# A change to a kernel

A Trainium2 kernel in raw Bass. Each change is traced through the code before it is run; then its result is given, and at the end why.

## The inputs

From the reference program:

~~~python
D_MODEL = 1024
BATCH = 1
SEQ = 512
DEPTH = 2
HEAD_DIM = 64
RET_HEADS = 4
FOX_HEADS = 4
RWKV_HEADS = 4
RET_W = RET_HEADS * HEAD_DIM
FOX_W = FOX_HEADS * HEAD_DIM
RWKV_W = RWKV_HEADS * HEAD_DIM
RET_CHUNK = 128
FOX_BLOCK = 128
ROPE_BASE = 10000.0
DECAY_LORA = 64
AAA_LORA = 64
GATE_LORA = 128
N_BRANCH = 3
D_FF = -(-(8 * D_MODEL) // (3 * 256)) * 256
NORM_EPS = 1e-6
RET_GN_EPS = 1e-5
RWKV_GN_EPS = 64e-5
RET_COLS = 4 * RET_W
FOX_COLS = 3 * FOX_W + FOX_HEADS
RWKV_COLS = 3 * RWKV_W + DECAY_LORA + AAA_LORA + GATE_LORA
GATE_COLS = N_BRANCH * D_MODEL
IN_COLS = RET_COLS + FOX_COLS + RWKV_COLS + GATE_COLS
DEPTH_2 = 1
ATTN_GROUPS = ((128, 1), (512, 4), (2048, 16))
N_ATTN_GROUPS = 3
HEADS_PER_GROUP = 8
HEAD_DIM_A = 64
ATTN_GROUP_WIDTH = HEADS_PER_GROUP * HEAD_DIM_A
ATTN_QKV_WIDTH = N_ATTN_GROUPS * ATTN_GROUP_WIDTH
DN_HEADS = 8
DN_HEAD_DIM = 128
DN_WIDTH = DN_HEADS * DN_HEAD_DIM
CONV_WIDTH = 4
CHUNK = 64
N_EXPERT_GROUPS = 4
TOP_K = 2
EPS = 1e-6
def setup_inputs(seed=0):
    out = dict(first_inputs(seed))
    for name, value in second_inputs(seed + 1).items():
        if name != "x":
            out[name + "_2"] = value
    return out
def setup_inputs(seed=0):
    import zlib
    import numpy as np
    out = dict(_drawn_inputs(seed))
    spreads = {}
    factors = {'ret_gn': 3.438,
     'fox_q_norm': 5.379,
     'fox_k_norm': 4.541,
     'rwkv_k_k': 31.509,
     'rwkv_k_a': 3.261,
     'rwkv_gn': 3.997,
     'q_norm_2': 8.0,
     'k_norm_2': 8.0,
     'dn_out_norm_2': 11.366,
     'b_router_group_2': 23.037,
     'b_router_expert_2': 40.654,
     'norm_ple_2': 39.681,
     'norm_ffn_2': 3.813}
    for name, (base, spread) in spreads.items():
        noise = np.random.default_rng([zlib.crc32(name.encode()), seed]).standard_normal(out[name].shape)
        drawn = base * np.exp(spread * noise) if base else spread * noise
        out[name] = __import__('jax').numpy.asarray(drawn.astype(out[name].dtype))
    for name, factor in factors.items():
        out[name] = (out[name] * factor).astype(out[name].dtype)
    return out
~~~

## The kernel

This version passes the check below. Parts that the changes do not touch are left out, as marked.

~~~python
import numpy as np
from contextlib import ExitStack, contextmanager
import concourse.bass as bass
from concourse import mybir
F32 = mybir.dt.float32
F32R = mybir.dt.float32r
ACT = mybir.ActivationFunctionType
ALU = mybir.AluOpType
AX = mybir.AxisListType
P = 128
S = 512
NT = S // P
D = 1024
# ... lines 14 to 24 left out
BASE, FIRST_LEVEL, LEVELS = 16, 4, 7
# ... lines 26 to 99 left out
    at = dict(also) if also else {}
    n = 0
    for k in names:
        at[k] = sb[:, n:n + widths[k]]
        n += widths[k]
    for j, k in enumerate(SCALARS):
        at[k] = at["scalars"][:, j:j + 1]
# ... lines 107 to 110 left out
    at, n = {}, 0
    for k, w in widths.items():
        at[k] = (n, n + w)
# ... lines 114 to 124 left out
class Mark:
    def __init__(self, sems, name, total=0):
        self.sem, self.total, self.base = sems(name), total, 0
    def over(self, total):
        mark = Mark(lambda name: self.sem, None, total)
        mark.begin()
        return mark
    def begin(self):
        self.base = self.total
    def up(self, n=1):
        self.total += n
        return self.sem, n
    def at(self, n):
        return self.sem, self.base + n
# ... lines 139 to 147 left out
        self.dve, self.act, self.after = dve, act, after
# ... lines 149 to 154 left out
        self.first, self.used_up, self.free_at, self.before, self.due = None, 0, 0, None, None
# ... lines 156 to 160 left out
        self.nc, self.ps, self.raw = nc, ps, raw
# ... lines 162 to 194 left out
        segments, before, on_bank, on_slot = 0, [], {}, {}
# ... lines 196 to 213 left out
        self.before = before
# ... lines 215 to 229 left out
    def pe(self, t):
        self.run("pe", t)
# ... lines 232 to 245 left out
        nc, pe, ps = self.nc, self.nc.tensor, self.ps
# ... lines 247 to 319 left out
        self.nc, self.sems, self.ps, self.flow, self.base_chunk = nc, sems, ps, flow, base_chunk
        self.pe, self.v, self.a = nc.tensor, nc.vector, nc.scalar
        self.signals = {}
# ... lines 323 to 330 left out
    def at(self, name, chunk, shape, dt=F32):
        return self.nc.alloc_sbuf_tensor_at(name, [P, *shape], dt, offset=self.base_chunk + int(chunk * 2048))
# ... lines 333 to 335 left out
    nc, ps, flow, pe, v, a = k.nc, k.ps, k.flow, k.pe, k.v, k.a
# ... lines 337 to 382 left out
    nc, ps, flow, pe, v, a, const = k.nc, k.ps, k.flow, k.pe, k.v, k.a, k.const
# ... lines 384 to 470 left out
def fox(k, l, proj, t0, ticks):
    H = 4
    nc, ps, flow, pe, v, a, const = k.nc, k.ps, k.flow, k.pe, k.v, k.a, k.const
# ... lines 474 to 636 left out
    def scalar_part():
        flow.act(prep(0))
        a.wait_ge(*k.table_a.at(16 * (l + 1)))
# ... lines 640 to 656 left out
        for j in range(4):
            a.wait_ge(*qk_log.at(j + 1))
            nc.scalar.activation(rs[:, j, :], rs[:, j, :], ACT.Exp, scale=-0.5).then_inc(*rstd.up())
# ... lines 660 to 674 left out
        for h in range(H):
            a.wait_ge(*rows_made.at(h + 1))
            nc.scalar.activation(minus_c[:, h, :], ps[(4, 5, 0, 1)[h]][:, :], ACT.Copy, scale=-1.0).then_inc(*minus_made.up())
# ... lines 678 to 696 left out
def rwkv_inputs(k, l, at):
    nc, ps, flow, pe, v, a, const = k.nc, k.ps, k.flow, k.pe, k.v, k.a, k.const
# ... lines 699 to 707 left out
    turned, tokens, csums, copied, centred, exps, used, values, kept, ready2 = k.marks(
# ... lines 709 to 789 left out
    def scalar_part():
# ... lines 791 to 794 left out
        nc.scalar.activation(th[:, 1, :], mx[:, 7, :], ACT.Tanh, scale=0.5).then_inc(*squashed.up())
        flow.act(at(.2))
        a.wait_ge(*halved.at(1))
        for j in range(2):
            a.wait_ge(*made.at(2 * j + 2))
            nc.scalar.activation(lw[:, j, :], ps[j][:, :], ACT.Tanh, bias=w0[:, j:j + 1], scale=0.5).then_inc(*gates.up())
            nc.scalar.activation(ag[:, j, :], ps[2 + j][:, :], ACT.Tanh, bias=a0[:, j:j + 1], scale=0.5).then_inc(*gates.up())
# ... lines 802 to 809 left out
        for j in range(2):
            a.wait_ge(*log.at(j + 1))
            nc.scalar.activation(th[:, j, :], th[:, j, :], ACT.Exp, scale=-0.5, bias=const["ln_2_15"]).then_inc(*rstd.up())
        k.tables(EXP_TANH)
        for j in range(2):
            a.wait_ge(*turned.at(j + 1))
            nc.scalar.activation(lw_tok[:, j * NT:(j + 1) * NT, :], ps[4 + j][:, :].rearrange("p (t n) -> p t n", t=NT),
                                 ACT.Copy).then_inc(*tokens.up())
# ... lines 818 to 832 left out
        a.wait_ge(*used.at(3))
        nc.scalar.activation(th[:, :, :], cm[:, :, :], ACT.Exp, scale=-1.0).then_inc(*exps.up())
        a.wait_ge(*centred.at(2))
# ... lines 836 to 842 stand in the diff
                             stop=True).then_inc(*made.up())
            nc.tensor.matmul(ps[2 + j][:, :], lora[HD:P, j * P:(j + 1) * P], mx[HD:P, 6, :], start=True,
                             stop=True).then_inc(*made.up())
# ... lines 846 to 864 left out
        pe.wait_ge(*tokens.at(2))
# ... lines 866 to 882 left out
def rwkv_pairs(k, l, ready2, v_kept, at):
    nc, ps, flow, pe, v, a, const = k.nc, k.ps, k.flow, k.pe, k.v, k.a, k.const
# ... lines 885 to 887 left out
    turned, tokens, pairs, lows, masked, kept = k.marks("pr_turned", "pr_tokens", "pr_pairs", "pr_lows", "pr_masked", "pr_kept")
    def tensor_part():
# ... lines 890 to 892 left out
        for g, (src, _, j) in enumerate(turns):
            if g >= 2:
                pe.wait_ge(*tokens.at(g - 1))
# ... lines 896 to 900 left out
        for u0 in range(0, 16, 2):
# ... lines 902 to 911 left out
            if h0 == 0:
                if n == 0:
                    pe.wait_ge(*tokens.at(4))
# ... lines 915 to 930 left out
    def scalar_part():
        flow.act(at(0))
        for g, (_, dst, j) in enumerate(turns):
            a.wait_ge(*turned.at(g + 1))
            nc.scalar.activation(dst[:, :, j * P:(j + 1) * P], ps[4 + g % 2][:, :].rearrange("p (t n) -> p t n", t=NT),
                                 ACT.Copy).then_inc(*tokens.up())
# ... lines 937 to 950 left out
def base_inverse(k, low, spare, turned, lows_ready, dram, at):
    nc, flow, v, a = k.nc, k.flow, k.v, k.a
    given, solved, term = (spare[:, m * 256:m * 256 + BASE * BASE] for m in range(3))
# ... lines 954 to 956 left out
    def scalar_part():
# ... lines 958 to 967 left out
        a.dma_start(dram["blocks_back"].rearrange("b u i j -> (b u) (i j)"), solved).then_inc(*lanes_left.up(16))
# ... lines 969 to 973 left out
    def vector_part():
# ... lines 975 to 978 left out
        nc.vector.memset(solved[:, 0:BASE * BASE:BASE + 1], 1.0).then_inc(*cleared.up())
# ... lines 980 to 1004 left out
def rwkv_inverse(k, masked, lows_kept, dram, at):
    nc, ps, flow, pe, v, a, const = k.nc, k.ps, k.flow, k.pe, k.v, k.a, k.const
# ... lines 1007 to 1011 left out
    inverse, turned, turned_kept, below, times, kept, update, update_t, stored, corner = k.marks(
# ... lines 1013 to 1025 left out
    def then(i, l, part=0):
        return at(0.6 + 0.4 * (i * (LV - L0 + 1) + (l - L0 + 1 if l else 0) + part) / ((LV - L0 + 1) * SETS))
    def tensor_part():
        for i in range(SETS):
            flow.pe(then(i, 0))
            for c in range(2):
                pe.wait_ge(*inverse.at(IN * i + c + 1))
                if i:
                    pe.wait_ge(*corner.at(2 * i))
# ... lines 1035 to 1067 left out
    def vector_part():
# ... lines 1069 to 1072 left out
        for i in range(SETS):
            flow.dve(then(i, 0))
            for c in range(2):
                if i:
                    v.wait_ge(*update_t.at(2 * i))
                    v.wait_ge(*stored.at(2 * i))
# ... lines 1079 to 1092 left out
    def scalar_part():
        for i in range(SETS):
# ... lines 1095 to 1108 left out
            for c in range(2):
                a.wait_ge(*turned_kept.at(IN * i + IN - 2 + c + 1))
                nc.scalar.activation(mine(g_all, i, c), TT[c][:, :, :], ACT.Copy).then_inc(*stored.up())
# ... lines 1112 to 1123 left out
def rwkv_scan(k, l, corner, at, norm):
    nc, ps, flow, pe, v, a, const = k.nc, k.ps, k.flow, k.pe, k.v, k.a, k.const
    ar, g_all, b_tok, k_tok, v_tok, z, u0, u1, fz, y = (k.ar, k.g_all, k.b_tok, k.k_tok, k.rw_v_tok, k.z, k.u0, k.u1, k.fz, k.y_rwkv)
    state, rhs, rhs_kept, solved, solved_kept, updates, outputs, added = k.marks(
# ... lines 1128 to 1219 left out
    at = k.at
# ... lines 1221 to 1235 left out
    k.sq, k.part = at("sq", 27, (2, S)), at("part", 29, (S,))
# ... lines 1237 to 1260 left out
def norm_steps(k, n, gain):
    nc, pe, v, a = k.nc, k.pe, k.v, k.a
    sq, part = (k.sq, k.part) if n < 5 else (k.sq_end, k.part_end)
# ... lines 1264 to 1269 left out
    def vector_part(c):
        if c == 1:
            v.wait_ge(*k.squares.at(8 * n + 2))
            nc.vector.tensor_tensor(part[:, :], sq[:, 0, :], sq[:, 1, :], ALU.add).then_inc(*k.parts.up())
        if c >= 2:
            v.wait_ge(*k.squares.at(8 * n + c + 1))
            v.wait_ge(*k.parts.at(7 * n + c - 1))
            nc.vector.tensor_tensor(part[:, :], part[:, :], sq[:, c % 2, :], ALU.add).then_inc(*k.parts.up())
# ... lines 1278 to 1280 left out
    def sum_part(pe):
        pe.wait_ge(*k.parts.at(7 * n + 7))
        nc.tensor.matmul(k.ps[0][:, :], k.const["ones"], part[:, :], start=True, stop=True).then_inc(*k.sums.up())
    def root_part(a, m):
# ... lines 1285 to 1287 left out
        nc.scalar.activation(k.root[:, :], k.root[:, :], ACT.Exp, scale=-0.5).then_inc(*k.roots.up())
# ... lines 1289 to 1293 left out
def mixer_units(k, l, dram):
    nc, flow, v, a = k.nc, k.flow, k.v, k.a
# ... lines 1296 to 1298 left out
    for c in range(22):
# ... lines 1300 to 1305 left out
        def more_tables(a, m):
            a.wait_ge(flow.products, flow.units[m].done)
            a.dma_start(k.table_a_sb[:, :], dram["tables_1a"]).then_inc(*k.table_a.up(16))
# ... lines 1309 to 1315 left out
def branch_units(k, l, b, dram):
    nc, flow, v, a = k.nc, k.flow, k.v, k.a
    operand = normed(k, 2 * l)
    for i0 in range(0, DC, 2):
# ... lines 1320 to 1322 left out
        for q in range(2):
            def scale(v, m, q=q):
                return nc.vector.tensor_tensor(k.sgf[:, q, :], k.ps[flow.units[m].bank][:, :], k.root[:, :], ALU.mult)
            def squash(a, m, q=q):
                k.tables(EXP_TANH)
                a.wait_ge(*flow.emptied_by(m))
                nc.scalar.activation(k.sgf[:, q, :], k.sgf[:, q, :], ACT.Tanh, scale=0.5).then_inc(*k.squashed.up())
            gates.append(flow.unit((6 if b < 2 else 4) + q, [(pieces[q], c * P) for c in range(DC)], operand(False),
                                   [(1, scale)], [(2, squash)]))
        for q in range(2):
# ... lines 1333 to 1343 left out
            def heads(a, m, i=i):
                a.wait_ge(*k.added.at(l * 2 * DC + DC + i + 1))
                nc.scalar.activation(k.mh[:, i, :], k.acc[:, i, :], ACT.Copy, scale=0.5).then_inc(*k.merged_heads.up())
# ... lines 1347 to 1355 left out
    nc, flow = k.nc, k.flow
# ... lines 1357 to 1360 left out
        def add(v, m, c=c):
# ... lines 1362 to 1374 left out
def feed_forward_units(k, l, dram):
    nc, flow = k.nc, k.flow
# ... lines 1377 to 1379 left out
    for f in range(FC):
        q = f % 2
        def scale(v, m, f=f, q=q):
            if f == 0:
                v.wait_ge(*k.roots.at(n + 1))
            return nc.vector.tensor_tensor(k.ff_gate[:, q, :], k.ps[flow.units[m].bank][:, :], k.root[:, :], ALU.mult)
        def squash(a, m, q=q):
            k.tables(EXP_TANH)
            a.wait_ge(*flow.emptied_by(m))
            nc.scalar.activation(k.sgf[:, q, :], k.ff_gate[:, q, :], ACT.Tanh, scale=0.5).then_inc(*k.ff_squashed.up())
# ... lines 1390 to 1396 left out
        def heads(a, m, f=f, q=q):
            a.wait_ge(*k.ff_done.at(l * FC + f + 1))
            nc.scalar.activation(k.ff_head[:, f, :], k.ff_up[:, q, :], ACT.Copy, scale=0.5).then_inc(*k.ff_heads.up())
# ... lines 1400 to 1403 left out
        gate, up = flow.piece(dram["w_gate_up"][l, 2 * f]), flow.piece(dram["w_gate_up"][l, 2 * f + 1])
# ... lines 1405 to 1410 left out
    def more_tables(a, m):
        a.wait_ge(flow.products, flow.units[m].done)
        for dst, src in ((k.w_beta, "w_beta"), (k.table_2a_sb, "tables_2a"), (k.table_2b_sb, "tables_2b"), (k.level_sb, "level_t")):
            a.dma_start(dst[:, :], dram[src]).then_inc(*k.table_2.up(16))
# ... lines 1415 to 1419 left out
PART = 4
# ... lines 1421 to 1439 left out
def second_memory(k, widths):
    at = k.at
# ... lines 1442 to 1472 left out
    k.state, k.r0, k.vn = at("state", 40, (PART, P)), at("r0", 41, (PART, P)), at("vn", 42, (PART, P))
# ... lines 1474 to 1482 left out
    nc, flow = k.nc, k.flow
# ... lines 1484 to 1501 left out
def conv_units(k, hf, dram):
    nc, flow, v, a = k.nc, k.flow, k.v, k.a
    operand = normed(k, 4)
    out = []
    for q in range(3):
        for c in range(PART):
            n, chunk = len(out), q * DN + hf * PART + c
            seen = hf * 12 + n
            p = flow.piece(dram["w_in_2"][CONV_UNIT + chunk])
            dst, tap, b = k.x[hf][q][:, c, :], k.param_2("conv")[:, 4 * chunk:4 * chunk + 4], n % 2
            def keep(v, m, b=b):
                return nc.vector.tensor_tensor(k.pad[:, b, 3:S + 3], k.ps[flow.units[m].bank][:, :], k.root[:, :], ALU.mult)
            def last_tap(a, m, b=b, dst=dst, tap=tap):
                a.wait_ge(*flow.emptied_by(m))
                nc.scalar.activation(dst, k.pad[:, b, 3:S + 3], ACT.Copy, scale=tap[:, 3:4]).then_inc(*k.tapped.up())
# ... lines 1517 to 1523 left out
            def squash(a, m, b=b, dst=dst, seen=seen):
                k.tables(EXP_TANH)
                a.wait_ge(*k.convolved.at(seen + 1))
                nc.scalar.activation(k.sgf2[:, b, :], dst, ACT.Tanh, scale=0.5).then_inc(*k.conv_squashed.up())
            def silu(v, m, b=b, dst=dst, seen=seen):
                v.wait_ge(*k.conv_squashed.at(seen + 1))
                nc.vector.scalar_tensor_tensor(dst, k.sgf2[:, b, :], 1.0, dst, ALU.add, ALU.mult).then_inc(*k.conv_done.up())
# ... lines 1531 to 1533 left out
def path_units(k, b, dram):
    nc, flow = k.nc, k.flow
    operand = normed(k, 4)
    depth, head, rest, split = ((4, k.ah, k.ar_rest, k.attn_split), (8, k.dh, k.dr, k.dn_split))[b]
    for i0 in range(0, DC, 2):
# ... lines 1539 to 1545 stand in the diff
                a.wait_ge(*flow.emptied_by(m))
                nc.scalar.activation(k.sgf2[:, q, :], k.sgf2[:, q, :], ACT.Tanh, scale=0.5).then_inc(*k.squashed_2.up())
            flow.unit(6 + q if b == 0 else 4 + q, [(pieces[q], c * P) for c in range(DC)], operand(False), [(1, scale)], [(2, squash)])
        for q in range(2):
            i = i0 + q
# ... lines 1551 to 1559 left out
            def heads(a, m, i=i):
                a.wait_ge(*k.added_2.at(i + 1))
                nc.scalar.activation(k.mh_2[:, i, :], k.acc_2[:, i, :], ACT.Copy, scale=0.5).then_inc(*k.merged_heads_2.up())
# ... lines 1563 to 1569 left out
def z_units(k, dram):
    nc, flow, v, a = k.nc, k.flow, k.v, k.a
    operand = normed(k, 4)
    for c in range(DC):
        p, q = flow.piece(dram["w_in_2"][Z_UNIT + c]), c % 2
        o = k.x[c // PART][0][:, c % PART, :]
        def keep(v, m, q=q):
            return nc.vector.tensor_tensor(k.zt[:, q, :], k.ps[flow.units[m].bank][:, :], k.root[:, :], ALU.mult)
        def squash(a, m, q=q):
            k.tables(EXP_TANH)
            a.wait_ge(*flow.emptied_by(m))
            nc.scalar.activation(k.sgf2[:, q, :], k.zt[:, q, :], ACT.Tanh, scale=0.5).then_inc(*k.z_squashed.up())
        def gate(v, m, c=c, q=q, o=o):
            v.wait_ge(*k.z_squashed.at(c + 1))
            k.dve_chain(nc.vector.scalar_tensor_tensor(k.zt[:, q, :], k.sgf2[:, q, :], 1.0, k.zt[:, q, :], ALU.add, ALU.mult))
            v.wait_ge(*k.out_normed.at(c + 1))
            nc.vector.tensor_tensor(k.zt[:, q, :], k.zt[:, q, :], o, ALU.mult).then_inc(*k.z_gated.up())
        def heads(a, m, c=c, q=q):
            a.wait_ge(*k.z_gated.at(c + 1))
            nc.scalar.activation(k.dh[:, c, :], k.zt[:, q, :], ACT.Copy, scale=0.5).then_inc(*k.z_heads.up())
# ... lines 1590 to 1595 left out
def unit_norm(k, chunks, sums, scale, done, at, after=None, beside=None):
    nc, ps, flow, pe, v, a = k.nc, k.ps, k.flow, k.pe, k.v, k.a
# ... lines 1598 to 1610 left out
    def scalar_part():
        k.tables(LN_EXP)
        def root(j):
            k.tables(LN_EXP)
            a.wait_ge(*log.at(j + 1))
            nc.scalar.activation(rs[:, j % roots, :], rs[:, j % roots, :], ACT.Exp, scale=-0.5).then_inc(*rstd.up())
# ... lines 1617 to 1626 left out
        for j in range(n):
# ... lines 1628 to 1632 left out
            nc.scalar.activation(rs[:, j % roots, :], ps[j % 4][:, :], ACT.Ln, bias=k.const["eps6"], scale=scale).then_inc(*log.up())
# ... lines 1634 to 1652 left out
def window_group(k, g, at_norm, at, beside=None, weights=None):
    nc, ps, flow, pe, v, a, const = k.nc, k.ps, k.flow, k.pe, k.v, k.a, k.const_2
# ... lines 1655 to 1861 left out
class Mixing:
# ... lines 1863 to 1866 left out
    def first_vector_part(self, last_exps):
# ... lines 1868 to 1871 left out
        over = low.unsqueeze(2).to_broadcast([P, 4, 3, 8])
# ... lines 1873 to 1887 left out
    nc, ps, flow, pe, v, a, const = k.nc, k.ps, k.flow, k.pe, k.v, k.a, k.const_2
# ... lines 1889 to 1961 left out
        k, nc, ps, pe, const = self.k, self.k.nc, self.k.ps, self.k.pe, self.k.const_2
# ... lines 1963 to 1992 left out
            nc.tensor.matmul(ps[4][:, U:2 * U], const["ones"], self.flat(k.g), start=True, stop=True).then_inc(*self.sums.up())
    def vector_step(self, j):
        k, nc, ps, v = self.k, self.k.nc, self.k.ps, self.k.v
# ... lines 1996 to 2051 left out
def delta_pairs(k, hf, at):
    nc, ps, flow, pe, v, a, const = k.nc, k.ps, k.flow, k.pe, k.v, k.a, k.const_2
    q, kk, vv = k.x[hf]
    dl, er, kb = k.dl, k.er, k.kb
    rows, betas, keys, queries, tokens, scaled, centred, decays, row_exps, lowered, attn, used, kept = k.marks(
# ... lines 2057 to 2108 left out
    def vector_part():
        v.wait_ge(*k.dn_normed.at(hf * 8 + 8))
        v.wait_ge(*k.gates_ready.at(2))
        for h in range(PART):
# ... lines 2113 to 2124 left out
            v.wait_ge(*tokens.at(2 * h + 1))
            nc.vector.tensor_tensor(mine(k.k_tail, h), ps[4][:, :].rearrange("p (n t) -> p n t", n=NT), wide(k.tail, h),
                                    ALU.mult).then_inc(*kept.up())
            v.wait_ge(*tokens.at(2 * h + 2))
# ... lines 2129 to 2135 left out
            nc.vector.tensor_tensor(mine(k.low_t, h), ps[3][:, :].rearrange("p (n t) -> p n t", n=NT),
                                    dl[:, h % 2, :].rearrange("p (n t) -> p n t", n=NT), ALU.mult).then_inc(*lowered.up())
# ... lines 2138 to 2152 left out
def delta_inverse(k, lowered, dram, at):
    nc, ps, flow, pe, v, a, const = k.nc, k.ps, k.flow, k.pe, k.v, k.a, k.const_2
# ... lines 2155 to 2158 left out
    inverse, first_t, turned, turned_kept, below, times, kept, update, update_t, stored, corner = k.marks(
# ... lines 2160 to 2172 left out
    def then(i, l, part=0):
        return at(0.5 + 0.5 * (i * (LV - L0 + 1) + (l - L0 + 1 if l else 0) + part) / ((LV - L0 + 1) * SETS))
    def tensor_part():
        for i in range(SETS):
            flow.pe(then(i, 0))
            for c in range(2):
                pe.wait_ge(*first_t.at(2 * i + c + 1))
                if i:
                    pe.wait_ge(*corner.at(2 * i))
# ... lines 2182 to 2217 left out
    def vector_part():
# ... lines 2219 to 2222 left out
        for i in range(SETS):
            flow.dve(then(i, 0))
            for c in range(2):
                if i:
                    v.wait_ge(*update_t.at(2 * i))
                    v.wait_ge(*stored.at(2 * i))
# ... lines 2229 to 2242 left out
    def scalar_part():
        for i in range(SETS):
# ... lines 2245 to 2258 left out
            for c in range(2):
                a.wait_ge(*turned_kept.at(IN * i + IN - 2 + c + 1))
                nc.scalar.activation(mine(k.low_t, i, c), TT[c][:, :, :], ACT.Copy).then_inc(*stored.up())
            for c in range(2):
                a.wait_ge(*stored.at(2 * i + c + 1))
                a.wait_ge(*update_t.at(2 * i + c + 1))
                nc.scalar.activation(mine(k.low_t, i, c)[0:H, :, H:P],
                                     BT[c][0:H, 0:4 * H].rearrange("p (u n) -> p u n", u=4), ACT.Copy).then_inc(*corner.up())
# ... lines 2267 to 2272 left out
def delta_scan(k, hf, corner, at):
    nc, ps, flow, pe, v, a, const = k.nc, k.ps, k.flow, k.pe, k.v, k.a, k.const_2
    q, kk, vv = k.x[hf]
    state, r0, vn = k.state, k.r0, k.vn
    ready, read, used, rhs, solved, kept, outputs, updates, out_kept = k.marks(
# ... lines 2278 to 2282 left out
    def tensor_part():
        flow.pe(at(0))
        pe.wait_ge(*corner.at(4))
        for n in range(NT):
# ... lines 2287 to 2292 left out
            if n >= 2:
                pe.wait_ge(*out_kept.at(n - 1))
# ... lines 2295 to 2302 left out
            last.then_inc(*solved.up())
# ... lines 2304 to 2313 left out
    def vector_part():
        flow.dve(at(0))
        v.wait_ge(*corner.at(4))
        nc.vector.memset(state[:, :, :], 0.0).then_inc(*ready.up())
        hs = slice(hf * PART, (hf + 1) * PART)
        for n in range(NT):
            flow.dve(at((n + .1) / NT))
            v.wait_ge(*read.at(n + 1))
            k.dve_chain(nc.vector.tensor_tensor(r0[:, :, :], half(ps[0]), k.mbeg[:, n, hs].unsqueeze(2).to_broadcast([P, PART, P]),
                                                ALU.mult))
            nc.vector.tensor_tensor(r0[:, :, :], r0[:, :, :], vv[:, :, n * P:(n + 1) * P], ALU.add).then_inc(*rhs.up())
            if n < NT - 1:
                v.wait_ge(*used.at(n + 1))
                k.dve_chain(nc.vector.tensor_tensor(state[:, :, :], state[:, :, :],
                                                    k.g_end[:, n, hs].unsqueeze(2).to_broadcast([P, PART, P]), ALU.mult))
# ... lines 2329 to 2332 left out
    def scalar_part():
        flow.act(at(0))
        for n in range(NT):
            flow.act(at((n + .4) / NT))
            a.wait_ge(*solved.at(n + 1))
# ... lines 2338 to 2342 left out
            nc.scalar.activation(q[:, :, n * P:(n + 1) * P], half(ps[2 + n % 2]), ACT.Copy).then_inc(*out_kept.up())
# ... lines 2344 to 2347 left out
    return out_kept
def mixer_2_units(k, dram):
    k.win_unit = [window_units(k, g, dram) for g in range(3)]
    k.conv_unit = [conv_units(k, hf, dram) for hf in range(2)]
# ... lines 2352 to 2354 left out
def mixer_2(k, dram):
    nc, flow, v = k.nc, k.flow, k.v
# ... lines 2357 to 2361 left out
    def part(t0, t1, f0, f1):
        return lambda done: t0 + (t1 - t0) * (f0 + (f1 - f0) * done)
    to(ends[0])
    v.wait_ge(*k.table_2.at(64))
    k.pe.wait_ge(*k.table_2.at(64))
    k.a.wait_ge(*k.table_2.at(64))
    k.dve_chain(nc.vector.tensor_scalar(k.gain8_2[:, :], k.param_2("q_norm"), HD ** -0.5, None, ALU.mult))
    nc.vector.memset(k.pad[:, :, 0:3], 0.0)
    k.beta_split, = k.marks("dg_split")
# ... lines 2371 to 2373 left out
    window_group(k, 0, part(ends[0], ends[1], 0, .2), part(ends[0], ends[1], .2, 1))
    gates = DeltaGates(k)
    window_group(k, 1, part(ends[1], ends[2], 0, .25), part(ends[1], ends[2], .25, 1), beside=gates)
    gates.last_scalar_part()
    mixing = Mixing(k)
    window_group(k, 2, part(ends[2], ends[3], 0, .12), part(ends[2], ends[3], .12, .7), weights=mixing)
    window_mix(k, mixing, gates, part(ends[2], ends[3], .7, 1))
    for hf in range(2):
# ... lines 2382 to 2394 stand in the diff
EXPERTS, TILES, RING = 4, 7, 9
LATE = {
    "router_heads": "sc_solved_kept", "router_rests": "fox_squared", "x_gained": "rw_tokens", "tokens_kept": "rw_copied",
# ... lines 2398 to 2404 left out
def third_memory(k, sems):
    at, flow = k.at, k.flow
# ... lines 2407 to 2409 left out
    k.picked = [at(f"picked_{n}", c, (D,)) for n, c in enumerate((17, 19))]
    k.tile_head = [at(f"tile_head_{n}", c, (DC, P), F32R) for n, c in enumerate((21, 23))]
    k.tile_rest = [at(f"tile_rest_{n}", c, (DC, P), F32R) for n, c in enumerate((25, 44))]
# ... lines 2413 to 2419 stand in the diff
    k.glu = [at(f"glu_{n}", c, (256,)) for n, c in enumerate((72, 72.5))]
    k.w_router = [at(f"w_router_{n}", 72 + n * 160 / 512, (160,), dt) for n, dt in enumerate((F32, F32R, F32R))]
    k.route_table = at("route_table", 73, (152,))
# ... lines 2423 to 2431 left out
    k.top, k.t1, k.t2, k.pg, k.w1, k.w2 = (small(n, (NT, 1)) for n in ("top", "t1", "t2", "pg", "w1", "w2"))
    k.sums_to, k.rank, k.over, k.times_over, k.slot, k.tile_of = (
        small("sums_to", (5, 4)), small("rank", (NT, 1)), small("over", (NT, 1)), small("times_over", (NT, 1)),
# ... lines 2435 to 2439 left out
    k.tile_is, k.token_is = small("tile_is", (NT, TILES)), small("token_is", (NT, TILES))
    k.scales, k.scales_is, k.slot_w = small("scales", (NT, 5)), small("scales_is", (NT, TILES * 5)), small("slot_w", (TILES * 5,))
    k.indices, k.positions, k.groups = small("indices", (TILES,), U32), small("positions", (NT,), U32), small("groups", (3,), U32)
    k.p_raw, k.p_head, k.p_rest = at("p_raw", 19, (2 * S,)), at("p_head", 23, (2, S), F32R), at("p_rest", 44, (2, S), F32R)
# ... lines 2444 to 2450 stand in the diff
def route_constants():
    t = np.zeros((P, 152), np.float32)
    t[:, 0:P] = np.arange(1, P + 1)
# ... lines 2454 to 2459 left out
def token_units(k, c, dram):
    nc, flow, b = k.nc, k.flow, 2 + c % 2
    def turn(pe, m):
# ... lines 2463 to 2472 left out
        pe.wait_ge(*k.late["x_gained"].at(c + 1))
        for t in range(NT):
            last = nc.tensor.transpose(k.ps[b][:, t * P:(t + 1) * P], k.x_gain[c % 2][:, t * P:(t + 1) * P], k.const["ident"])
# ... lines 2476 to 2488 stand in the diff
    k.token_unit.append(flow.unit(None, [], None, [(.2, rows)] if c == DC - 1 else [], [(.5, store)], turns=turn, free=[], ticks=2))
def route_units(k):
    nc, flow = k.nc, k.flow
# ... lines 2492 to 2506 left out
    def token_sums(pe, m):
        pe.wait_ge(*k.parts.at(7 * 5 + 7))
        for t in range(NT):
            last = nc.tensor.matmul(k.ps[1][:, t:t + 1], k.part_end[:, t * P:(t + 1) * P], k.const["ones"][:, 0:1], start=True, stop=True)
        return last
    def token_root(a, m):
        k.tables(LN_EXP)
        a.wait_ge(*done(m))
        k.act_chain(nc.scalar.activation(k.root_tok[:, :], k.ps[1][:, 0:NT], ACT.Ln, scale=1.0 / D, bias=k.const["eps6"]))
        nc.scalar.activation(k.root_tok[:, :], k.root_tok[:, :], ACT.Exp, scale=-0.5).then_inc(*k.roots.up())
    flow.unit(None, [], None, [], [(.3, token_root)], turns=token_sums, free=[], ticks=1)
# ... lines 2518 to 2537 left out
    flow.unit(None, [], None, [(.1, group_of)], turns=logits_turn, free=[], ticks=1)
    def flat(x):
        return x.rearrange("p t n -> p (t n)")
    def counts_turn(pe, m):
        pe.wait_ge(*k.late["moe_counts"].at(1))
        nc.tensor.matmul(k.ps[5][:, 0:16], k.const_2["upto"], flat(k.eq[:, :, :]), start=True, stop=False)
        nc.tensor.matmul(k.ps[5][:, 0:16], k.const["ones"], flat(k.sums_to[:, 0:4, :]), start=False, stop=True)
        return nc.tensor.matmul(k.ps[5][:, 16:20], k.const["ones"], k.sums_to[:, 4, :], start=True, stop=True)
    def ranks(v, m):
# ... lines 2547 to 2552 left out
        nc.vector.tensor_scalar(k.over[:, :, :], k.rank[:, :, :], 128.5, None, ALU.is_ge)
# ... lines 2554 to 2572 left out
    flow.unit(None, [], None, [(.1, ranks)], turns=counts_turn, free=[], ticks=2)
# ... lines 2574 to 2581 left out
    def first_weights(v, m):
# ... lines 2583 to 2591 left out
        nc.vector.tensor_tensor(k.w2[:, :, :], k.t2[:, :, :], k.t1[:, :, :], ALU.subtract).then_inc(*k.late["moe_gap"].up())
# ... lines 2593 to 2628 left out
    nc, flow = k.nc, k.flow
# ... lines 2630 to 2639 left out
    nc, flow, n = k.nc, k.flow, 2 * j + half
# ... lines 2641 to 2662 left out
    flow = k.flow
# ... lines 2664 to 2677 left out
def expert_up(k, i, dram):
    nc, flow = k.nc, k.flow
# ... lines 2680 to 2686 left out
    def squash(a, m):
# ... lines 2688 to 2693 left out
        nc.scalar.activation(k.glu_th[q][:, :], k.ps[bank][:, 0:256], ACT.Tanh, scale=w[:, 0:1]).then_inc(*k.late["glu_squashed"].up())
# ... lines 2695 to 2702 left out
    nc, flow, q = k.nc, k.flow, i % 2
# ... lines 2704 to 2717 left out
    flow.unit(None, [], None, [(.5, rests)], [(.4, heads)], turns=turn, free=[], ticks=1)
def expert_down(k, i, dram):
    nc, flow = k.nc, k.flow
# ... lines 2721 to 2732 left out
    def p_heads(a, m):
        a.wait_ge(*k.router_landed.at(48))
# ... lines 2735 to 2766 left out
def ple_units(k, dram):
    nc, flow, v, a = k.nc, k.flow, k.v, k.a
# ... lines 2769 to 2788 left out
        def add(v, m, c=c):
# ... lines 2790 to 2796 left out
    for c0 in range(0, DC, 2):
        pieces = load(dram["ple_gate"][c0 // 2])
        for q in range(2):
            c = c0 + q
            def scale(v, m, c=c, q=q):
                if c == 0:
                    v.wait_ge(*k.roots.at(7))
                return nc.vector.tensor_tensor(k.sgf_end[:, q, :], k.ps[4 + c % 4][:, :], k.root[:, :], ALU.mult)
            def squash(a, m, q=q):
                k.tables(EXP_TANH)
                a.wait_ge(*flow.emptied_by(m))
                nc.scalar.activation(k.sgf_end[:, q, :], k.sgf_end[:, q, :], ACT.Tanh, scale=0.5).then_inc(*k.late["ple_squashed"].up())
# ... lines 2809 to 2814 left out
            flow.unit(4 + c % 4, [(pieces[q], r * P) for r in range(DC)], operand(first),
                      [({0: 9, 1: 2}.get(c, 1), scale), ({0: 11, 1: 5}.get(c, 3), gated)],
                      [(1, root_part), (10, squash)] if first else [({1: 4}.get(c, 2), squash)],
                      after=sum_part if first else None)
def end_units(k, sems, dram):
    nc, flow, v, a = k.nc, k.flow, k.v, k.a
    third_memory(k, sems)
# ... lines 2822 to 2830 left out
    flow.block(k.w_router[0][:, :], dram["w_router"], k.router_landed, first=after_z)
    router_landed = k.router_landed.at(16)
    def merged(first):
        return lambda t: (k.mh_2[:, t, :], k.mr_2[:, t, :], k.merged_rests_2.at(t + 1) if first else None)
    def gained(a, m, c):
        if c >= 2:
            a.wait_ge(flow.products, flow.units[k.token_unit[c - 2]].done)
        nc.scalar.activation(k.x_gain[c % 2][:, :], k.xT[:, c, :], ACT.Copy, scale=k.param_2("norm_ffn")[:, c:c + 1]).then_inc(
            *k.late["x_gained"].up())
        if c == 0:
            a.wait_ge(*router_landed)
# ... lines 2842 to 2853 left out
    k.late_landed = [m.over(m.total) for m in k.x_landed] + [Mark(sems, "late_landed_4")] + [
        m.over(m.total) for m in flow.landed]
    def after_paths(sp):
        sp.wait_ge(*k.added_2.at(DC))
    flow.block(k.route_table[:, :], dram["route_table"], k.router_landed, first=after_paths)
    k.route_landed = k.router_landed.at(32)
# ... lines 2860 to 2866 left out
def gathers(k, dram):
    nc, flow, g = k.nc, k.flow, k.nc.gpsimd
    h_rows, y_rows = dram["h_rows"], dram["y_rows"]
    def pick(j):
        if j >= 2:
            g.wait_ge(flow.products, flow.units[k.tile_unit[j - 2]].done)
        nc.gpsimd.indirect_dma_start(
# ... lines 2874 to 2880 stand in the diff
    for j in range(TILES):
        if j + 2 < TILES:
            pick(j + 2)
# ... lines 2884 to 2891 left out
def store_out(k, dram):
    sp, stored = k.nc.sync, k.stored[0]
    for c in range(DC):
        sp.wait_ge(*k.late["ple_done"].at(c + 1))
        sp.dma_start(dram["out"][c * P:(c + 1) * P, :], k.xT[:, c, :]).then_inc(*stored.up(16))
    sp.wait_ge(stored.sem, stored.total)
def stream(nc, sems, ps, dram, xT, act, widths, base, base_chunk, pk_2):
    raw, w_head, w_rest = (nc.alloc_sbuf_tensor_at(n, [P, m, 1024], dt, offset=base_chunk + c * 2048)
                           for n, m, dt, c in (("flow_raw", RAW_SLOTS, F32, 0), ("flow_head", 2, F32R, 8), ("flow_rest", 2, F32R, 12)))
    flow = Flow(nc, sems, ps, raw, w_head, w_rest)
    k = First(nc, sems, ps, flow, base_chunk)
# ... lines 2903 to 2909 left out
    k.const_2 = constant_views(k.table_2a_sb, TABLES_2A, widths, constant_views(k.table_2b_sb, TABLES_2B, widths, base))
    k.const_2["level_t"] = k.level_sb[:, :]
    k.split = [Mark(sems, f"split_{b}") for b in range(3)]
    (k.h_heads, k.h_rests, k.squares, k.parts, k.sums, k.roots, k.squashed, k.added, k.merged_heads, k.merged_rests,
     k.ff_squashed, k.ff_done, k.ff_heads, k.ff_rests, k.table_a, k.loaded) = (Mark(sems, n) for n in (
         "h_heads", "h_rests", "norm_squares", "norm_parts", "norm_sums", "norm_roots", "gates_squashed", "paths_added",
         "merged_heads", "merged_rests", "ff_squashed", "ff_done", "ff_heads", "ff_rests", "table_a_landed", "params_landed"))
    k.first_landed = Mark(sems, "first_params_landed")
    (k.tapped, k.convolved, k.conv_squashed, k.conv_done, k.squashed_2, k.added_2, k.merged_heads_2, k.merged_rests_2, k.z_squashed,
     k.z_gated, k.z_heads, k.attn_split, k.dn_split, k.table_2, k.qk_done, k.win_done, k.gates_ready, k.dn_normed, k.out_normed) = (
        Mark(sems, n) for n in (
            "conv_tapped", "conv_convolved", "conv_squashed", "conv_done", "gates_squashed_2", "paths_added_2", "merged_heads_2",
            "merged_rests_2", "z_squashed", "z_gated", "z_heads", "attn_split", "dn_split", "table_2_landed", "qk_done",
            "win_done", "gates_ready", "dn_normed", "out_normed"))
    k.x_landed = [Mark(sems, f"x_landed_{m}", 16) for m in range(4)]
# ... lines 2925 to 2933 left out
    end_units(k, sems, dram)
# ... lines 2935 to 2938 left out
    for dst, src in ((k.pk[:, :, :], dram["params_1"]), (base["all"], dram["tables_0"])):
        nc.scalar.dma_start(dst, src).then_inc(*k.first_landed.up(16))
    forgets = Mark(sems, "forget_weights")
    scalar_part, vector_part, _, _ = norm_steps(k, 0, k.param(0, "mix_norm"))
    k.tables(EXP_TANH)
    k.a.wait_ge(*k.first_landed.at(32))
    k.v.wait_ge(*k.first_landed.at(32))
    k.pe.wait_ge(*k.first_landed.at(32))
# ... lines 2947 to 2953 left out
    for dst, src in ((k.table_b_sb[:, :], dram["tables_1b"]), (k.lora[:, :, :], dram["lora_1"]), (pk_2, dram["params_2"])):
        nc.scalar.dma_start(dst, src).then_inc(*k.loaded.up(16))
    nc.scalar.dma_start(k.table_a_sb[:, :], dram["tables_1a"]).then_inc(*k.table_a.up(16))
# ... lines 2957 to 2962 left out
    for to, eng in ((flow.pe, k.pe), (flow.dve, k.v), (flow.act, k.a)):
        to(k.times[0][0] + 2)
        eng.wait_ge(*k.loaded.at(48))
    for l in range(LAYERS):
# ... lines 2967 to 2971 left out
        def part(f0, f1):
            return lambda done: whole(f0 + (f1 - f0) * done)
# ... lines 2974 to 2979 left out
        corner = rwkv_inverse(k, masked, lows, dram, part(.58, .8))
# ... lines 2981 to 2989 left out
def program(nc, dram, widths):
    with ExitStack() as ctx:
        ps = [ctx.enter_context(nc.psum_tensor(f"bank{b}", [P, S], F32)) for b in range(8)]
# ... lines 2993 to 2997 left out
        with ExitStack() as signals:
            held = []
            def sems(name):
                held.append(signals.enter_context(nc.semaphore(name)))
                return held[-1]
            stream(nc, sems, ps, dram, xT, (head, rest), widths, base, -(-nc.sbuf_base // 64) * 64, pk_2[:, :])
# ... lines 3004 to 3008 left out
def kernel(**inputs):
# ... lines 3010 to 3065 left out
    dram = {k: nc.dram_tensor(f"in_{k}", v.shape, F32, kind="ExternalInput").ap() for k, v in arrays.items()}
    dram["out"] = nc.dram_tensor("out", (D, S), F32, kind="ExternalOutput").ap()
    for name in ("blocks", "blocks_back"):
        dram[name] = nc.dram_tensor(name, (P // BASE, BASE, BASE, BASE), F32, kind="Internal").ap()
    dram["h_rows"] = nc.dram_tensor("h_rows", (S, D), F32, kind="Internal").ap()
    dram["y_rows"] = nc.dram_tensor("y_rows", (TILES * P, D), F32, kind="Internal").ap()
# ... lines 3072 to 3074 left out
~~~

## The check

Each version is built for the chip and then run in the instruction-level simulator with its race detector on. The run must end, and the outputs must be finite and agree with the reference within bounds. A version can fail by a data race, a semaphore race, a deadlock, NaN or inf, wrong values, a read of memory that it has not written, or a refusal by the build. The simulator fills memory that was never written with NaN and refuses most reads of bytes that still belong to an earlier tile.

## Change 1, to the kernel above

~~~diff
--- before.py
+++ after.py
@@ -836,7 +836,7 @@
         nc.scalar.activation(lw[:, :, :], lw[:, :, :], ACT.Exp).then_inc(*exps.up())
         flow.act(at(1))
     def tensor_part():
-        flow.pe(at(.1))
+        flow.pe(at(.19))
         pe.wait_ge(*squashed.at(1))
         for j in range(2):
             nc.tensor.matmul(ps[j][:, :], lora[0:HD, j * P:(j + 1) * P], th[0:HD, 0, :], start=True,
@@ -1539,7 +1539,9 @@
         pieces = [flow.piece(dram["w_in_2"][Z_UNIT + DC + b * DC + i]) for i in (i0, i0 + 1)]
         both = [flow.piece(dram[("path_a", "path_b")[b]][i]) for i in ((i0 // 2,), (i0, i0 + 1))[b]]
         for q in range(2):
-            def scale(v, m, q=q):
+            def scale(v, m, q=q, i0=i0):
+                if b == 0 and i0 == 0:
+                    v.wait_ge(*k.conv_done.at(23 + q))
                 return nc.vector.tensor_tensor(k.sgf2[:, q, :], k.ps[flow.units[m].bank][:, :], k.root[:, :], ALU.mult)
             def squash(a, m, q=q):
                 k.tables(EXP_TANH)
@@ -2382,13 +2384,14 @@
         t0, t1 = ends[3 + hf] + 9, ends[4 + hf] + (9 if hf == 0 else 0)
         to(t0)
         q, kk, _ = k.x[hf]
+        begun, normed_by, paired, solved = ((0, .12, .35, .75), (.1, .2, .4, .77))[hf]
         k.norm_sq, k.norm_rs = k.dn_sq, k.dn_rs
         unit_norm(k, [(x[:, c, :], gain, x[:, c, :], k.conv_done.at(hf * 12 + n * PART + c + 1))
                       for n, (x, gain) in enumerate(((q, k.const_2["dn_half_scale"]), (kk, k.const_2["half"]))) for c in range(PART)],
-                  k.const_2["ones"], 0.25, k.dn_normed, part(t0, t1, 0, .12), k.out_normed.at(PART) if hf else None)
-        lowered = delta_pairs(k, hf, part(t0, t1, .12, .35))
-        corner = delta_inverse(k, lowered, dram, part(t0, t1, .35, .75))
-        out_kept = delta_scan(k, hf, corner, part(t0, t1, .75, .92))
+                  k.const_2["ones"], 0.25, k.dn_normed, part(t0, t1, begun, normed_by), k.out_normed.at(PART) if hf else None)
+        lowered = delta_pairs(k, hf, part(t0, t1, normed_by, paired))
+        corner = delta_inverse(k, lowered, dram, part(t0, t1, paired, solved))
+        out_kept = delta_scan(k, hf, corner, part(t0, t1, solved, .92))
         k.norm_sq, k.norm_rs = k.out_sq, k.out_rs
         unit_norm(k, [(q[:, c, :], k.param_2("dn_out_norm"), q[:, c, :], out_kept.at(NT)) for c in range(PART)],
                   k.const_2["ones"], 1.0 / P, k.out_normed, part(t0, t1, .92, 1))
@@ -2413,7 +2416,7 @@
     k.glu_head = [at(f"glu_head_{n}", c, (256,), F32R) for n, c in enumerate((27, 27.5))]
     k.glu_rest = [at(f"glu_rest_{n}", c, (256,), F32R) for n, c in enumerate((70, 70.5))]
     k.y_tile = [at(f"y_tile_{n}", c, (D,)) for n, c in enumerate((46, 68))]
-    k.tokens = [at(f"tokens_{n}", c, (NT, P)) for n, c in enumerate((46, 47))]
+    k.tokens = [at(f"tokens_{n}", c, (NT, P)) for n, c in enumerate((46, 47, 68, 69))]
     k.x_gain = [at(f"x_gain_{n}", c, (S,)) for n, c in enumerate((70, 71))]
     k.router_rows = at("router_rows", 71, (S,))
     k.glu_th = [at(f"glu_th_{n}", c, (256,)) for n, c in enumerate((71, 71.5))]
@@ -2444,7 +2447,9 @@
     k.sgf_end = at("sgf_end", 68, (2, S))
     k.back = [at(f"back_{n}", c, (D,)) for n, c in enumerate((40, 42, 52, 54))]
     k.ple = [at(f"ple_{n}", c, (4, S)) for n, c in enumerate((56, 60))]
-    k.router_landed, k.stored = k.loaded.over(48), [k.table_a.over(32), k.table_2.over(64)]
+    k.router_landed, k.stored = k.loaded.over(48), [k.table_a.over(32), k.table_2.over(64), k.first_landed.over(32)]
+    k.signals["dg_split"] = Mark(sems, "dg_split")
+    k.stored += [k.signals["dg_split"].over(2)]
     k.picked_landed = [Mark(sems, f"picked_landed_{n}") for n in range(2)]
     k.y_stored = [Mark(sems, f"y_stored_{n}") for n in range(2)]
     k.back_landed = [(m.sem, 16 * n) for m, n in zip(k.picked_landed + k.y_stored, (5, 4, 5, 4))]
@@ -2476,13 +2481,13 @@
         return last
     def store(a, m):
         a.wait_ge(flow.products, flow.units[m].done)
-        if c >= 2:
-            a.wait_ge(*k.stored[c % 2].at(16 * (c // 2)))
-        nc.scalar.activation(k.tokens[c % 2][:, :, :], k.ps[b][:, :].rearrange("p (t n) -> p t n", n=P), ACT.Copy).then_inc(
+        if c >= 4:
+            a.wait_ge(*k.stored[c % 4].at(16))
+        nc.scalar.activation(k.tokens[c % 4][:, :, :], k.ps[b][:, :].rearrange("p (t n) -> p t n", n=P), ACT.Copy).then_inc(
             *k.late["tokens_kept"].up())
         a.wait_ge(*k.late["tokens_kept"].at(c + 1))
-        a.dma_start(dram["h_rows"].rearrange("(t p) d -> p t d", p=P)[:, :, c * P:(c + 1) * P], k.tokens[c % 2][:, :, :]).then_inc(
-            *k.stored[c % 2].up(16))
+        a.dma_start(dram["h_rows"].rearrange("(t p) d -> p t d", p=P)[:, :, c * P:(c + 1) * P], k.tokens[c % 4][:, :, :]).then_inc(
+            *k.stored[c % 4].up(16))
     def rows(v, m):
         v.wait_ge(flow.products, flow.units[m].done)
         nc.vector.tensor_copy(k.router_rows[0:20, :], k.ps[0][0:20, :]).then_inc(*k.late["moe_rows"].up())
@@ -2874,7 +2879,7 @@
             out=k.picked[j % 2][:, :], out_offset=None, in_=h_rows,
             in_offset=bass.IndirectOffsetOnAxis(ap=k.indices[:, j:j + 1], axis=0)).then_inc(*k.picked_landed[j % 2].up(16))
     for m in k.stored:
-        g.wait_ge(*m.at(64))
+        g.wait_ge(*m.at(32))
     g.wait_ge(*k.late["moe_indices"].at(1))
     pick(0)
     pick(1)
~~~

### Trace

1. Hunks in order.
- `rwkv_inputs.tensor_part`: `flow.pe(at(.1))` becomes `at(.19)`. This is the point in PE's program where the LoRA matmuls into banks 0 to 3 stand among the unit products.
- `path_units.scale`: gains `i0=i0` and, for `b == 0 and i0 == 0`, a wait on `conv_done.at(23 + q)`. It touches `sgf2`.
- `mixer_2`: the fractions become a tuple. hf=0 keeps 0, .12, .35, .75; hf=1 takes .1, .2, .4, .77.
- `k.tokens`: two slots become four, adding chunks 68 and 69.
- `k.stored`: gains `first_landed.over(32)` and a mark over `dg_split` with base 2. `signals["dg_split"]` is made early.
- `store`: modulus 4, wait at 16 once c >= 4.
- `gathers`: waits `m.at(32)` on every mark.

2. LoRA placement. ScalarE does `flow.act(at(.2))` and then waits `made.at(2)`. Could PE at .19 wait on a unit step that ScalarE has yet to reach? ScalarE's own steps up to .2 stand before its wait, so everything it owes to units before .19 is already in its program. PE first needs `squashed.at(1)`, which ScalarE gives before `at(.2)`, with no dependence on `made`. VectorE's position in this function is left out, so only the ScalarE half closes from the printed lines. The data are the same: banks 0 to 3, `lora`, `th` and `mx` have no new writer between .1 and .19 in what is printed.

3. The wait in `scale`. For q=0 the value is 23, for q=1 it is 24. In `conv_units`, `seen = hf*12 + n` and b = n % 2. The last two units have n=10, seen=22, b=0 and n=11, seen=23, b=1. Their `silu` steps raise `conv_done` to 23 and 24 after reading `sgf2[:, 0]` and `sgf2[:, 1]`. So each q waits for the last reader of the slot it overwrites. The total over both halves is 2 * 12 = 24, so the values are reachable.

4. Can that wait deadlock, since `silu` and `scale` both run on VectorE? It would need `silu` to stand after `scale` in VectorE's program. The conv step depths are left out. In that order the previous version would have overwritten `sgf2[:, q]` before `silu` read it, and the conv output would be wrong; that kernel passes, and this hunk leaves the unit steps' relative order alone. The wait therefore looks back at work already issued. The names are sound: `b` is the function's argument, and `i0` and `q` are bound as defaults, so a late call sees the right values.

5. Fractions. hf=0 gets the same four numbers, so only hf=1 moves. Its norm runs .1 to .2, pairs .2 to .4, inverse .4 to .77, scan .77 to .92, then output norm .92 to 1, unchanged. The intervals are monotone and meet end to end. `part` returns a lambda over its own arguments, so rebinding the tuple names is harmless. The data edges remain: `conv_done.at(hf*12 + n*PART + c + 1)`, `out_normed.at(PART)`, `dn_normed.at(hf*8 + 8)`, `corner.at(4)`, `out_kept.at(NT)`. Does a unit need something that is now later? `z_units.gate` waits `out_normed.at(c + 1)`, and that norm's place has not moved. Starting dn_norm later only relaxes its need for conv results. The scan has .15 rather than .17 of the span, which shifts placement and no wait. Exact unit ticks are left out.

6. Token slots by hand. Each tile is 4 * 128 fp32 = 2048 bytes, exactly one chunk, so 68 and 69 do not overlap each other or `x_gain` at 70 and 71.
- c=0 to 3: slots 0 to 3, no wait, DMAs raise marks 0 to 3 by 16.
- c=4: waits `stored[0].at(16)`. Only c=0's DMA has been issued on that mark then, because c=4's own DMA follows the wait on the same queue. Full 16 means the read of slot 0 has finished, as the Trainium skill's DMA page says.
- c=7: slot 3 waits for c=3's DMA in the same way.
Each mark ends at 32. `g.wait_ge(*m.at(32))` over four marks thus covers all eight stores before any gather of `h_rows`, and intermediate counts cannot stand in, since two DMAs on one mark are never in flight together.

7. Bases. `over(total)` calls `begin`, so at(16) is total + 16. `first_landed` gets two DMAs of 16, which is 32, and PE, VectorE and ScalarE waited for 32 at the start. Its base is right. `table_a` at 32 and `table_2` at 64 (four loads) are as before. For `dg_split` the base is 2. Its increments lie in left-out lines near `k.beta_split, = k.marks("dg_split")`; the name suggests a head and a rest of `w_beta`, but this cannot be read off. `marks` is left out too. If it looks names up in `k.signals`, the early entry is the same object and its semaphore is shared. `over` built a separate Mark, so later counting on one does not shift the other. A base other than 2 would make the waits early or unreachable; no printed line contradicts 2.

8. Other users of 68 and 69. `y_tile[1]` at 68 has `(D,)`, 4096 bytes, and covers both. Is it written while a token store still reads? Expert work needs `picked`, whose gathers follow the four waits at 32, so all token DMAs have finished. `sgf_end` at 68 already shares bytes with `y_tile[1]` and belongs to the later PLE units. The earlier tenants from `second_memory`, such as `sgf2` and `acc_2`, are at chunks left out. If one is still live when the token stores run, c=2 would corrupt it. The separate name `sgf_end` at 68 hints that `sgf2` lies elsewhere, but no printed line closes that.

9. `store_out` uses `stored[0]` and waits on `stored.total`. The mark now receives 2 * 16 from tokens and 8 * 16 from outputs, and total is counted by `up`, so no stale constant of 64 remains. The output stores follow `ple_done`, far behind Pool's wait at 32. PSUM bank `b = 2 + c % 2` and the `tokens_kept` count are unchanged; one increment per c still stands. The new destinations are ordinary SBUF fp32, legal for ScalarE and DMA.

10. Weighing. Slot arithmetic, semaphore thresholds and the conv wait all agree with the printed code. The open points are the `dg_split` count, the old tenants of 68 and 69, and VectorE's position in `rwkv_inputs`. The riskiest new access is ScalarE's write of `k.tokens[2]` at chunk 68; its reuse is closed by `a.wait_ge(*k.stored[c % 4].at(16))` and the handover to `y_tile` by `g.wait_ge(*m.at(32))`. The forecast is a pass; an unseen overlap could show as a data race.

Verdict before the run: it passes the check (chance of passing: 77 in 100).

### Result

The version passed the check.

## Why change 1 passed

A near version failed with a data race:

~~~text
RaceCondition: Single-core race (core 0)
WRITE(sgf_2_180) without proper synchronization with prior op READ(sgf_2_180) which is DVE instruction #1784, but this WRITE is only synchronized with DVE instructions through #1780.
[cut]
~~~

From that version to this one:

~~~diff
--- before.py
+++ after.py
@@ -1540,5 +1540,7 @@
         both = [flow.piece(dram[("path_a", "path_b")[b]][i]) for i in ((i0 // 2,), (i0, i0 + 1))[b]]
         for q in range(2):
-            def scale(v, m, q=q):
+            def scale(v, m, q=q, i0=i0):
+                if b == 0 and i0 == 0:
+                    v.wait_ge(*k.conv_done.at(23 + q))
                 return nc.vector.tensor_tensor(k.sgf2[:, q, :], k.ps[flow.units[m].bank][:, :], k.root[:, :], ALU.mult)
             def squash(a, m, q=q):
~~~

The easiest place to break is the hand-over of `sgf2` from the last convolution units to the first gates of path 0. `silu` reads `k.sgf2[:, b, :]` on VectorE, and `scale` writes `k.sgf2[:, q, :]` on VectorE. The added `v.wait_ge(*k.conv_done.at(23 + q))` orders them. The last two convolution units have n = 10 and 11 in half 1, so seen = 22 and 23 with b = 0 and 1. Their `silu` increments bring `conv_done` to 23 and 24, one for each slot that q = 0 and q = 1 overwrite.

The near version lacks only that wait. Its message names a READ of `sgf_2_180` by DVE #1784 and a WRITE synchronized with DVE only through #1780. It does not name the writer; likely it is `scale`, with #1784 a late `silu`. The deciding rule comes from the message and the repair together: a wait placed on VectorE before a VectorE write removes the race, so being later on the same queue is not counted as order, and a wait or an explicit drain is needed.

The earlier passing kernel has the same `scale` without the wait. Likely another VectorE wait between the two covered it, and the new fractions for half 1 moved such work away. The placement lines are left out, so this is not settled. What the unwaited pair does on a chip is not run.

The trace in hindsight. The forecast was right. Step 3 decided it: 2 * 12 = 24 increments, and waits at 23 and 24 that match slots 0 and 1. Step 4 handled deadlock by program order, but the trace never said why two VectorE steps already in order need the wait, which is what the near version's message and its repair show. Steps 2, 5, 7 and 8 leaned on left-out lines. The pass settles for the simulator the VectorE placement of step 2, the unit ticks of step 5, the count of step 7 and the old tenants of step 8.

To carry over. When a change moves filler work away from between two units that share a scratch slot, find the slot's last reader and a semaphore wait that covers its completion before the next write, even if both run on VectorE.
